# A change to a kernel

A Trainium2 kernel in raw Bass. Each change is traced through the code before it is run; then its result is given, and at the end why.

## The inputs

From the reference program:

~~~python
D_MODEL = 1024
BATCH = 1
SEQ = 256
DEPTH = 1
GRID_W = 64
MEM_LEN = 256
HG_HEADS = 8
HG_DIM = 128
HG_WIDTH = HG_HEADS * HG_DIM
HG_CHUNK = 64
NA_HEADS = 8
NA_DIM = 64
NA_WIDTH = NA_HEADS * NA_DIM
NA_KH = 8
NA_KW = 16
CA_HEADS = 4
CA_DIM = 128
CA_WIDTH = CA_HEADS * CA_DIM
N_BRANCH = 3
D_FF = 2816
CONV_W = 3
EPS = 1e-6
F_FLOOR = 1e-12
MASK_NEG = -1e30
IN_SIZES = (HG_WIDTH,) * 5 + (NA_WIDTH,) * 3 + (CA_WIDTH,) + (D_MODEL,) * N_BRANCH
IN_COLS = sum(IN_SIZES)
DEPTH_2 = 2
N_MIXERS = 2
N_RWKV_LAYERS = (DEPTH_2 + 1) // 2
N_GMLP_LAYERS = DEPTH_2 // 2
N_MEM = 256
RWKV_HEAD = 64
RWKV_HEADS = D_MODEL // RWKV_HEAD
LORA_DECAY = 64
LORA_AAA = 64
LORA_GATE = 160
GN_EPS = 64e-5
GMLP_CHUNK = 128
GMLP_WIDTH = 2 * D_MODEL
GMLP_GROUP_DIM = 128
GMLP_GROUPS = GMLP_WIDTH // GMLP_GROUP_DIM
XATTN_HEADS = 4
XATTN_HEAD_DIM = D_MODEL // XATTN_HEADS
RMS_EPS = 1e-6
_drawn_inputs = setup_inputs
def setup_inputs(seed=0):
    out = dict(first_inputs(seed))
    for name, value in second_inputs(seed + 1).items():
        if name != "x":
            out[name + "_2"] = value
    return out
def setup_inputs(seed=0):
    import zlib
    import numpy as np
    out = dict(_drawn_inputs(seed))
    spreads = {}
    factors = {'norm_mix': 3.487,
     'hg_gnorm': 4.847,
     'na_rpb': 3.557,
     'mem_norm': 8.0,
     'conv_b': 5.129,
     'mem_norm_2': 6.436,
     'xattn_norm_2': 8.0,
     'rwkv_w1_2': 4.467,
     'rwkv_w2_2': 4.595,
     'rwkv_k_k_2': 3.447,
     'rwkv_ln_b_2': 8.0,
     'gmlp_v_norm_2': 6.969,
     'ffn2_norm_2': 3.661,
     'gmlp_b_s_2': 2.883}
    for name, (base, spread) in spreads.items():
        noise = np.random.default_rng([zlib.crc32(name.encode()), seed]).standard_normal(out[name].shape)
        drawn = base * np.exp(spread * noise) if base else spread * noise
        out[name] = __import__('jax').numpy.asarray(drawn.astype(out[name].dtype))
    for name, factor in factors.items():
        out[name] = (out[name] * factor).astype(out[name].dtype)
    return out
~~~

## The kernel

This version passes the check below. Parts that the changes do not touch are left out, as marked.

~~~python
from contextlib import ExitStack
import numpy as np
import concourse.bass as bass
from concourse import mybir
F32 = mybir.dt.float32
F32R = mybir.dt.float32r
I32 = mybir.dt.int32
ALU = mybir.AluOpType
ACT = mybir.ActivationFunctionType
AX = mybir.AxisListType.X
P = 128
D = 1024
KT = D // P
T = 256
# ... lines 15 to 19 left out
NA_H, NA_D, NA_COLS, NA_WIN = 8, 64, 64, 16
CA_H, CA_D = 4, 128
XA_H, XA_D = 4, 256
RW_H, RW_D, CH = 16, 64, 64
# ... lines 24 to 37 left out
COL_EPS, COL_GN_EPS = 40, 41
PARAMS = [
# ... lines 40 to 43 left out
    ("rwkv_r_k_2", 8), ("rwkv_ln_w_2", 8), ("rwkv_ln_b_2", 8),
# ... lines 45 to 53 left out
CONSTS = ["ident", "ones", "head_ones", "causal"]
# ... lines 55 to 60 left out
SEGMENTS = [
    ("mem_k", 2, 2), ("mem_v", 2, 2), ("w_in", 40, 40), ("na_o", 4, 2), ("ca_o", 4, 2), ("hg_o", 4, 4),
    ("w_out", 4, 4), ("ffn0", 22, 33), ("ffn1", 22, 33), ("mem2_k", 4, 4), ("rw_k", 4, 4), ("lora", 0, 1),
    ("rw_r", 4, 5), ("lora2", 0, 1), ("mem2_v", 4, 4), ("rw_v", 4, 4), ("rw_o", 4, 4), ("xq0", 4, 4), ("xo0", 4, 4),
# ... lines 65 to 76 left out
OPERAND = {n: i for i, n in enumerate(
    ["mem", "mix0", "hg", "merged", "ffn0", "ffn1", "mem2", "rw_k", "rw_w", "rw_a", "rw_g", "rw_r", "lora", "rw_v",
     "rw_o", "x0", "ffn2", "ffn3", "mix2", "gm0", "gm1", "x1", "ffn4"])}
MIXED = {"rw_k": 2, "rw_w": 1, "rw_a": 4, "rw_g": 5, "rw_r": 0, "rw_v": 3}
NORM = {n: i for i, n in enumerate(
    ["mem", "mix0", "ffn0", "mem2", "ffn1", "mix1", "x0", "ffn2", "ffn3", "mix2", "x1", "ffn4", "fin2"])}
LATE = ("ffn0", "ffn1", "x0", "ffn2", "ffn3", "x1", "ffn4")
PLAIN = {n: i for i, n in enumerate(n for n in NORM if n not in LATE)}
SEM_NAMES = """
consts_in x_in mem_in mem2_in bias_in rows_in out_done piece_done high_done low_done op_high op_low u_evac
att_low zero_row inner_zero hidden_made hidden_high att_high att_gates norm_sq norm_part acc_done norm_sum
norm_var norm_std norm_out x_up gate_ready gate_scaled hidden_ready conv_mid gelu_ready dve_chain
att_scores att_max att_exp att_prob att_turned att_turned_sb att_out lb_zero lb_exp bias_ready conv_done
# ... lines 90 to 97 stand in the diff
    pass
class Link:
    def __init__(self, eng, sem):
        self.eng, self.sem, self.n, self.iv = eng, sem, 0, 0
    def __call__(self, ins):
        self.n += 1
        ins.then_inc(self.sem, 1)
# ... lines 105 to 110 left out
def build(nc, a):
    ctx = ExitStack()
    with ctx:
        def sb(name, shape):
            return ctx.enter_context(nc.sbuf_tensor(name, shape, F32))
        t = Bag()
        def both(name, pages=1):
            at = -(-nc.sbuf_base // 32) * 32
            plain = sb(name, [P, pages * FP])
# ... lines 120 to 122 left out
        t.x = sb("x", [P, FP])
        t.h, (t.h_r,) = both("h")
        t.sq, (t.sq_r,) = both("sq")
        t.work, (t.work_r,) = both("work")
        t.raw = [sb(f"raw{i}", [P, 2048]) for i in range(RAW_SLOTS)]
        t.wh = [ctx.enter_context(nc.sbuf_tensor(f"wh{i}", [P, 1024], F32R)) for i in range(PIECE_SLOTS)]
        t.wl = [ctx.enter_context(nc.sbuf_tensor(f"wl{i}", [P, 1024], F32R)) for i in range(PIECE_SLOTS)]
        t.pages, t.page_r = both("pages", N_PAGES)
        t.page = [t.pages[:, i * FP:(i + 1) * FP] for i in range(N_PAGES)]
        t.const = sb("const", [P, N_CONST])
        t.param = sb("param", [P, N_PARAM + 2 * KT])
        t.rstd = sb("rstd", [P, T])
# ... lines 135 to 140 stand in the diff
        s["raw_in"] = [ctx.enter_context(nc.semaphore(f"raw_in{i}")) for i in range(RAW_SLOTS)]
        block = ctx.enter_context(nc.Block())
        @block.sync
        def _(sp):
            load_program(sp, a, t, s)
        @block.tensor
        def _(pe):
# ... lines 148 to 157 left out
def cst(t, name, rows=P):
    return t.const[0:rows, CCOL[name]:CCOL[name] + 128]
def folded(t, name):
    return t.const[:, CCOL[name]:CCOL[name] + CH]
def par(t, name, i=0, n=1):
    c = PCOL[name] + i
    return t.param[:, c:c + n]
def tiles(ap, n=KT):
    return ap.rearrange("p (n t) -> p n t", n=n)
def load_program(sp, a, t, s):
    def load(n, slot, first=False):
        if not first:
            sp.wait_ge(s["low_done"], n * 2 - 2)
        src = a.stream[n] if isinstance(n, int) else a.stream[bass.ds(n, 1)].rearrange("a p n -> p (a n)")
        sp.dma_start(t.raw[slot][:], src).then_inc(s["raw_in"][slot], 16)
# ... lines 173 to 198 left out
def tensor_program(pe, t, s):
    ps = t.ps
# ... lines 201 to 212 left out
    def up_piece(n, bank, b, hf, act, name=None, at_=None):
# ... lines 214 to 225 left out
    def token_piece(n, bank, b, hf, act, name=None):
# ... lines 227 to 237 left out
    def up_block(n, bank, b, act, name=None):
        for hf in range(2):
            up_piece(n, bank, b, hf, act, name)
    def token_block(n, bank, b, act, name=None):
# ... lines 242 to 268 left out
    def norm_sum(name):
        parts, bank = norm_partial(t, name), 6 if name == "mem2" else 4
        for hf in range(2):
            pe.wait_ge(s["norm_part"], 2 * NORM[name] + hf + 1)
            mm = pe.matmul(ps[:, bank, 0:T], cst(t, "ones"), parts[:, hf * T:(hf + 1) * T], start=hf == 0, stop=hf == 1)
# ... lines 274 to 303 left out
        for bank in range(4, 8):
# ... lines 305 to 324 left out
    def attention(g0, heads, head, between=lambda g, stage: None):
# ... lines 326 to 336 left out
        def turn(g):
# ... lines 338 to 340 left out
            for qb in range(TB):
                for mb in range(TB):
                    mm = pe.transpose(ps[:, 6, mb * 256 + qb * P:mb * 256 + (qb + 1) * P],
                                      att_buf(t, g)[:, qb * 256 + mb * P:qb * 256 + (mb + 1) * P], cst(t, "ident"))
# ... lines 345 to 390 left out
    mem_parts = (t.page_r[2], t.page_r[1])
# ... lines 392 to 455 left out
    cross = tuple(t.page_r[5][:, c:c + half] for c in (0, half))
    half_project("ca_o", cross, 0, 1)
    for q in range(4):
        pe.wait_ge(s["hg_sq"], q + 1)
        pe.matmul(ps[:, 4 + q, :], cst(t, "ones"), t.page[6][:, q * 512:(q + 1) * 512],
                  start=True, stop=True).then_inc(s["hg_var"], 1)
    half_project("ca_o", cross, 1, 3)
    project("hg_o", (t.page_r[6], t.page_r[13]), name="hg")
    project("w_out", (t.page_r[11], t.page_r[10]), name="merged")
    ffn(0, "ffn0", "ffn0")
    ffn(1, "ffn1", "ffn1")
    mem2 = (t.page_r[5], t.page_r[6])
# ... lines 468 to 485 left out
        mm = split_mm(ps[:, 7, 0:T], [x[:, k * P:(k + 1) * P] for x in w],
                      [x[:, k * T:(k + 1) * T] for x in mix_parts(t, "rw_g")], start=k == 0, stop=k == KT - 1)
# ... lines 488 to 507 left out
    for q in range(4):
# ... lines 509 to 511 left out
        pe.matmul(ps[:, 4 + q, :], cst(t, "head_ones"), t.page[13][:, q * 512:(q + 1) * 512],
# ... lines 513 to 524 left out
    for q in range(4):
        if q == 0:
            pe.wait_ge(s["rw_bonus_in"], 1)
            pe.wait_ge(s["lora_out"], 9)
        pe.matmul(ps[:, 4 + q, :], cst(t, "head_ones"), t.work[:, q * 512:(q + 1) * 512],
                  start=True, stop=True).then_inc(s["rw_bonus_sum"], 1)
    project("mem2_v", mem2, first=2, n=2, token=True)
    def turn_tokens(q):
        src = (t.page[4], t.page[11], t.page[9])[q // 4]
        b, c0 = q % 4 // 2, q % 2 * 4
        if q == 0:
# ... lines 536 to 548 stand in the diff
        turn_tokens(q)
    project("rw_v", mix_parts(t, "rw_v"), first=2, n=2)
    for q in range(8, 12):
        turn_tokens(q)
    A, B, K, R = t.page[3], t.page[4], t.page[11], t.page[7]
    def halves(c, b):
        return [slice(c * T + (2 * b + par) * CH, c * T + (2 * b + par + 1) * CH) for par in range(2)]
    rows = (slice(0, CH), slice(CH, P))
# ... lines 557 to 565 left out
    def lower_matrices(g):
        if g == 1:
            pe.wait_ge(s["rw_t_sb"], 12)
        if g >= 2:
            pe.wait_ge(s["rw_z_sb"], inv_at(g - 2, len(LEVELS) - 2) + 1)
# ... lines 571 to 581 left out
    def invert_y(g, lv):
        bank, level, inv = 4 * (g % 2), rw_level(t, g), rw_inverse(t, g)
        if lv == 0:
            pe.wait_ge(s["rw_xx"], g + 1)
            pe.wait_ge(s["rw_plain"], 6 * (g // 2) + 2 * (g % 2) + 2)
        else:
            pe.wait_ge(s["rw_z_sb"], inv_at(g, lv - 1) + 1)
        pe.wait_ge(s["rw_lm"], inv_at(g, lv) + 1)
        for u, par, e in crossed():
# ... lines 591 to 593 left out
        mm.then_inc(s["rw_y"], 1)
    def invert_z(g, lv):
        bank, y, inv = 4 * (g % 2) + 2, rw_product(t, g), rw_inverse(t, g)
        if lv == 0:
            pe.wait_ge(s["rw_plain"], 6 * (g // 2) + 5 + g % 2)
        pe.wait_ge(s["rw_y_sb"], inv_at(g, lv) + 1)
        for turned in range(0 if lv < len(LEVELS) - 2 else 1, 2):
            for u, par, e in crossed():
                at_, x = (4 * e + u) * CH, e * 512 + 256 + u * CH
                made, kept = y[rows[par], at_:at_ + CH], inv[rows[par], x:x + CH]
                left, right = (made, kept) if turned else (kept, made)
                mm = pe.matmul(ps[rows[par], bank + e, turned * 256 + u * CH:turned * 256 + (u + 1) * CH],
                               left, right, start=True, stop=True)
        mm.then_inc(s["rw_z"], 1)
# ... lines 608 to 617 left out
    def token_cols(b, c, e):
        return slice(b * D + c * P + e * RW_D, b * D + c * P + (e + 1) * RW_D)
# ... lines 620 to 623 left out
        par, b = n_ % 2, n_ // 2
# ... lines 625 to 638 left out
        par, b = n_ % 2, n_ // 2
# ... lines 640 to 649 left out
        par, b = n_ % 2, n_ // 2
# ... lines 651 to 658 left out
        par, b = n_ % 2, n_ // 2
# ... lines 660 to 667 left out
    def read(n_, c, e, left, right):
        key = (c // 2, e)
        at_ = c % 2 * T + n_ * CH
        mm = pe.matmul(ps[rows[e], c // 2, at_:at_ + CH], left, right, start=key not in begun, stop=False,
                       skip_group_check=True)
        begun.add(key)
# ... lines 674 to 690 left out
    pe.wait_ge(s["rw_masked"], 3 * (KT // 2))
    for g in range(KT // 2):
        pe.wait_ge(s["rw_z_sb"], inv_at(g, len(LEVELS) - 2) + 1)
# ... lines 694 to 711 left out
            for p in range(2):
                push(n_, p)
    for n_ in range(1, NCH):
        mm = read_state(n_)
    mm.then_inc(s["rw_turn"], 1)
    for p in range(2):
        pe.wait_ge(s[f"rw_u_sb{p}"], NCH)
# ... lines 719 to 728 stand in the diff
                  start=True, stop=True).then_inc(s["rw_var"], 1)
    project("rw_o", (t.page_r[10], t.page_r[7]), name="rw_o")
    def memory_heads(i):
        g0 = NA_H + CA_H + XA_H * i
        def scores(h):
            pe.wait_ge(s["u_evac"], SEG[f"xq{i}"] + h + 1)
            for qb in range(TB):
# ... lines 736 to 740 left out
        def turn(h):
# ... lines 742 to 744 left out
            for qb in range(TB):
                for mb in range(TB):
                    mm = pe.transpose(ps[:, memory_bank(i, "turned", h), mb * 256 + qb * P:mb * 256 + (qb + 1) * P],
                                      memory_probs(t, h)[:, qb * 256 + mb * P:qb * 256 + (mb + 1) * P], cst(t, "ident"))
# ... lines 749 to 760 left out
    def memory_attention(i, name):
# ... lines 762 to 775 left out
        for k in range(4):
            n = SEG[f"xo{i}"] + k
            bank_free(n)
            for hf in range(2):
                w = piece(BLK[f"xo{i}"] + k, hf)
                for kk in range(4):
# ... lines 782 to 784 left out
                    for j in range(2):
                        mm = split_mm(ps[:, n % BANKS, j * T:(j + 1) * T],
                                      [x[:, kk * 256 + j * P:kk * 256 + (j + 1) * P] for x in w],
                                      [t.page_r[q][:, c * T:(c + 1) * T] for q in (2, 1)],
# ... lines 789 to 810 left out
    for q in range(4):
        n, b = SEG["gm_o"] + q, BLK["gm_o"] + 2 * q
        bank_free(n)
        for k4 in range(4):
            w = piece(b + k4 // 2, k4 % 2)
            for j in range(2):
                for kk in range(4):
# ... lines 818 to 820 left out
                    mm = split_mm(ps[:, n % BANKS, j * T:(j + 1) * T],
                                  [x[:, kk * 256 + j * P:kk * 256 + (j + 1) * P] for x in w],
                                  [t.page_r[first + k // KT][:, k % KT * T:(k % KT + 1) * T] for first in (10, 7)],
# ... lines 824 to 827 left out
    for q in range(4):
        pe.wait_ge(s["norm_part"], 2 * NORM["fin2"] + q + 1)
        mm = pe.matmul(ps[:, 4, 0:T], cst(t, "ones"), final_partial(t, q), start=q == 0, stop=q == 3)
# ... lines 831 to 842 left out
def hidden_parts(t, k):
    return t.page_r[2][:, k * 512:(k + 1) * 512], t.work_r[:, k * 512:(k + 1) * 512]
def mix_parts(t, name):
    i = mix_slot(name)
    return t.page_r[10 + i], t.page_r[1 + i]
# ... lines 848 to 876 left out
def branch_out(t, g):
# ... lines 878 to 881 left out
    return slice(0, P), t.page_r[5][:, c:c + T], t.page_r[5][:, 1024 + c:1024 + c + T]
def memory_out(t, h):
    return t.page_r[2][:, h * 512:(h + 1) * 512], t.page_r[1][:, h * 512:(h + 1) * 512]
# ... lines 885 to 910 left out
def rw_level(t, g):
    return group(t.sq[:, :], g % 2)
def rw_product(t, g):
    return group(t.sq[:, :], 2 + g % 2)
# ... lines 915 to 927 left out
def norm_table(t, s):
    x, h, seg = t.x[:, :], t.h[:, :], SEG
    up = lambda n, f: (s["x_up"], 4 * f + 2, 2)
    rows = {
# ... lines 932 to 937 left out
        "x0": (x, (s["u_evac"], seg["rw_o"] + 2, 2), ("xattn_norm_2", 0), h),
# ... lines 939 to 946 left out
def NORM_HIGH(t, name):
    return {"mem": t.page_r[2], "mem2": t.page_r[5]}.get(name, t.sq_r)
def NORM_LOW(t, name):
    return {"mem": t.page_r[1], "mem2": t.page_r[6]}.get(name, t.h_r)
def scalar_program(act, a, t, s):
    ps = t.ps
    norms = norm_table(t, s)
    f = act.activation
    def high(b, halves=(0, 1)):
# ... lines 956 to 960 left out
        for hf in halves:
            if not isinstance(b, int) or b0 >= 2:
                act.wait_ge(s["piece_done"], b * 2 + (hf - 3))
            f(t.wh[(2 * b0 + hf) % PIECE_SLOTS][:], t.raw[b0 % 2][:, hf * 1024:(hf + 1) * 1024],
              ACT.Copy).then_inc(s["high_done"], 1)
# ... lines 966 to 968 left out
    def operand_high(name, src, dst, ready, width=512):
        for q in range(4):
            c = slice(q * width, (q + 1) * width)
            ready(q)
            f(dst[:, c], src[:, c], ACT.Copy).then_inc(s["op_high"], 1)
    def operand_quarter(name, src, dst, q):
        c = slice(q * 512, (q + 1) * 512)
        act.wait_ge(s[name], q + 1)
        f(dst[:, c], src[:, c], ACT.Copy).then_inc(s["op_high"], 1)
    def norm_squares(name, dst, halves=(0, 1)):
        i = NORM[name]
        src, (sem, first, step), _, _ = norms[name]
        if i:
            act.wait_ge(s["norm_part"], 2 * i)
        for hf in halves:
            act.wait_ge(sem, first + step * hf)
            c = slice(hf * 1024, (hf + 1) * 1024)
            f(dst[:, c], src[:, c], ACT.Square).then_inc(s["norm_sq"], 1)
    def log_root(dst, src, scale, col, var_read):
        f(dst, src, ACT.Ln, scale=scale, bias=t.stat[:, col:col + 1]).then_inc(s[var_read], 1)
# ... lines 989 to 996 left out
    def joint_root(name):
# ... lines 998 to 1000 left out
        f(log, ps[:, 4, 0:T], ACT.Ln, scale=1.0 / D, bias=eps).then_inc(s["fin_log"], 1)
# ... lines 1002 to 1008 left out
        f(log2, var, ACT.Ln, scale=1.0 / D, bias=eps).then_inc(s["fin_log2"], 1)
# ... lines 1010 to 1016 left out
    def late_norm(name, prev=None):
        src, (sem, first, step), gain, _ = norms[name]
# ... lines 1019 to 1031 left out
    def take(n, bank, b, dst, func=ACT.Copy):
        act.wait_ge(s["piece_done"], b * 2 + 2)
        src = ps[:, bank, :]
        if len(dst.shape) == 3:
            src = src.rearrange("p (b c) -> p b c", b=dst.shape[1])
        f(dst, src, func).then_inc(s["u_evac"], 1)
    def take_run(seg, page, first=0, n=4, func=ACT.Copy):
# ... lines 1039 to 1055 left out
    def attention(g0, heads, scale, dst, between=lambda g, stage: None):
        def exp(g):
# ... lines 1058 to 1061 left out
            for qb in range(TB):
                c = slice(qb * 256, (qb + 1) * 256)
                src = buf[:, c] if g < NA_H else ps[:, 4 + g % 2, c]
# ... lines 1065 to 1068 left out
        for g in range(g0, g0 + heads):
# ... lines 1070 to 1075 left out
            turned, made = (x.rearrange("p (n q) -> p n q", q=P) for x in (att_turned(t, g), ps[:, 6, :]))
            f(turned, made[:, :, ::-1] if g < NA_H else made, ACT.Copy).then_inc(s["att_turned_sb"], 1)
# ... lines 1078 to 1080 left out
            f(high_, ps[rows, 7, 0:high_.shape[1]], ACT.Copy).then_inc(s["att_high"], 1)
# ... lines 1082 to 1100 left out
    def log(dst, src):
        f(dst, src, ACT.Ln).then_inc(s["hg_log"], 1)
# ... lines 1103 to 1120 left out
        page, k = (t.page[4], t.page[8], t.page[9], t.page[2])[at_ // 4 - 6], at_ % 4
# ... lines 1122 to 1155 left out
        for par, rows in enumerate(halves):
# ... lines 1157 to 1190 left out
    for q in range(4):
        c = slice(q * 512, (q + 1) * 512)
        act.wait_ge(s["hg_av"], q + 1)
        f(t.page[13][:, c], ps[:, 4 + q, :], ACT.Copy, scale=HG_D ** -0.5).then_inc(s["hg_o"], 1)
        act.wait_ge(s["hg_o"], q + 1)
        f(t.page[6][:, c], t.page[13][:, c], ACT.Square).then_inc(s["hg_sq"], 1)
    for q in range(4):
        act.wait_ge(s["hg_var"], q + 1)
        log_root(t.page[0][:, q * 512:(q + 1) * 512], ps[:, 4 + q, :], 1.0 / HG_D, COL_EPS, "hg_varsb")
# ... lines 1200 to 1204 left out
    operand_high("hg", t.page[13], t.page_r[6], lambda q: act.wait_ge(s["hg_out"], q + 1))
    highs("ca_o", 1, 1)
    for q in range(4):
        highs("hg_o", q, 1)
        if q:
            operand_quarter("merged", t.page[10], t.page_r[11], q - 1)
    operand_quarter("merged", t.page[10], t.page_r[11], 3)
    highs("w_out", n=3)
    def hidden_high(fi, st, k):
        act.wait_ge(s["hidden_made"], st + (fi * FIT + 1))
        f(hidden_parts(t, k)[0], t.work[:, k * 512:(k + 1) * 512], ACT.Copy).then_inc(s["hidden_high"], 1)
    def ffn(fi, seg, early, late, prev=None, end=lambda *step: None):
# ... lines 1217 to 1229 left out
        def two_steps(i, first=False):
            for k in range(2):
# ... lines 1232 to 1242 left out
                if fi == 1 and first and k == 1:
                    operand_high("mem2", t.page[6], t.page_r[5],
# ... lines 1245 to 1286 left out
    def blocks(seg, page, first, n=1):
# ... lines 1288 to 1306 left out
    f(t.work[64:P, T:2 * T], ps[64:P, 5, 0:T], ACT.Copy)
    for j in range(2):
        ins = f(t.work[:, (2 + j) * T:(3 + j) * T], ps[:, 6 + j, 0:T], ACT.Sigmoid)
# ... lines 1310 to 1312 left out
    def take_read(k):
        n = SEG["rw_r"] + k
        act.wait_ge(s["piece_done"], 2 * (BLK["rw_r"] + 1 + k) + (1 if k == 0 else 2))
        f(t.page[7][:, k * 512:(k + 1) * 512], ps[:, n % BANKS, :], ACT.Copy).then_inc(s["u_evac"], 1)
# ... lines 1317 to 1326 left out
    for q in range(4):
        c = slice(q * 512, (q + 1) * 512)
        act.wait_ge(s["rw_kk"], q + 1)
        f(t.page[13][:, c], t.page[4][:, c], ACT.Square).then_inc(s["rw_kk2"], 1)
# ... lines 1331 to 1334 left out
    f(t.page[3], t.page[3], ACT.Exp, scale=-RATE).then_inc(s["rw_exp"], 1)
    f(t.page[11], t.page[2], ACT.Exp, scale=RATE).then_inc(s["rw_exp"], 1)
    f(t.page[2], t.page[2], ACT.Exp, scale=-RATE).then_inc(s["rw_exp"], 1)
    highs("rw_r", 3, 1)
    take_read(2)
    for q in range(4):
        c = slice(q * 512, (q + 1) * 512)
        act.wait_ge(s["rw_kkfloor"], q + 1)
        f(t.page[13][:, c], t.page[13][:, c], ACT.Ln).then_inc(s["rw_kkln"], 1)
# ... lines 1344 to 1353 left out
    f(t.page[13][:, 0:1024].rearrange("p (a b) -> p a b", a=2), ps[:, 4:6, :], ACT.Copy)
    f(t.page[13][:, 1024:].rearrange("p (a b) -> p a b", a=2), ps[:, 6:8, :], ACT.Copy).then_inc(s["lora_out"], 1)
    memory_values(0)
    act.wait_ge(s["rw_mix"], 4 * len(MIXED))
    for q in range(4):
        c = slice(q * 512, (q + 1) * 512)
        act.wait_ge(s["rw_bonus_sum"], q + 1)
        f(t.page[0][:, c], ps[:, 4 + q, :], ACT.Copy).then_inc(s["rw_bonus_sb"], 1)
    memory_values(2)
    def take_turned(first, n):
        for q in range(first, first + n):
# ... lines 1365 to 1367 left out
            f(dst[:, b * D + half * 512:b * D + (half + 1) * 512], ps[:, 4 + q % 4, :], ACT.Copy).then_inc(s["rw_t_sb"], 1)
# ... lines 1369 to 1372 left out
    def plain(made, g, bank, col, page):
        act.wait_ge(s[made], g + 1)
        f(group(page, g).rearrange("p (e n) -> p e n", e=2), ps[:, bank:bank + 2, col:col + 256],
          ACT.Copy).then_inc(s["rw_plain"], 1)
    for g0 in range(0, KT // 2, 2):
# ... lines 1378 to 1382 left out
        for lv in range(len(LEVELS) - 1):
            for g in (g0, g0 + 1):
                bank = 4 * (g % 2)
                act.wait_ge(s["rw_y"], inv_at(g, lv) + 1)
                f(rw_product(t, g).rearrange("p (e n) -> p e n", e=2), ps[:, bank:bank + 2, 0:256],
                  ACT.Copy).then_inc(s["rw_y_sb"], 1)
    for n_ in range(NCH):
        b, po = n_ // 2, slice(CH * (n_ % 2), CH * (n_ % 2 + 1))
        act.wait_ge(s["rw_rhs1"], n_ + 1)
        f(rw_rhs(t)[po, 512:1024].rearrange("p (e n) -> p e n", e=2), ps[po, 2:4, b * 256:(b + 1) * 256],
# ... lines 1393 to 1407 stand in the diff
        log_root(t.page[2][:, c], ps[:, 4 + q, :], 1.0 / RW_D, COL_GN_EPS, "rw_varsb")
    for q in range(4):
# ... lines 1410 to 1415 stand in the diff
        g0 = NA_H + CA_H + XA_H * i
        def exp(h):
            act.wait_ge(s["att_max"], g0 + h + 1)
            for qb in range(TB):
                c, st = slice(qb * 256, (qb + 1) * 256), memory_stat(h) + qb
                ins = f(memory_probs(t, h)[:, c], ps[:, memory_bank(i, "score", h), c], ACT.Exp,
                        bias=t.stat[:, st + 2:st + 3], scale=XA_D ** -0.5, accum_out=t.stat[:, st + 4:st + 5])
            ins.then_inc(s["att_exp"], 1)
        def turned(h):
            act.wait_ge(s["att_turned"], g0 + h + 1)
            f(memory_turned(t, h), ps[:, memory_bank(i, "turned", h), :], ACT.Copy).then_inc(s["att_turned_sb"], 1)
        def out(h):
            act.wait_ge(s["att_out"], g0 + h + 1)
            f(memory_out(t, h)[0], ps[:, memory_bank(i, "out", h), :], ACT.Copy).then_inc(s["att_high"], 1)
# ... lines 1430 to 1449 left out
    memory_attention(0, BLK["rw_o"] + 3)
# ... lines 1451 to 1455 left out
    for k in range(8):
# ... lines 1457 to 1460 left out
        for b in range(TB):
            ins = f(t.work[:, b * 256:(b + 1) * 256], t.page[2 + b][:, c], ACT.Square,
                    accum_out=t.stat[:, 16 + 2 * k + b:17 + 2 * k + b])
        ins.then_inc(s["gm_vnorm"], 1)
    f(t.stat[:, 42:43], t.stat[:, COL_EPS:COL_EPS + 1], ACT.Sqrt)
    act.wait_ge(s["gm_vvar"], 1)
    f(t.stat[:, 34:36], t.stat[:, 34:36], ACT.Sqrt).then_inc(s["gm_vstd"], 1)
    act.wait_ge(s["gm_vstd"], 1)
    for q in range(4):
        c = slice(q * 512, (q + 1) * 512)
        f(t.page[3][:, c], t.page[3][:, c], ACT.Copy, scale=t.stat[:, 35:36]).then_inc(s["gm_vout1"], 1)
    for page in range(2):
        operand_high(f"gm{page}", t.page[7 + page], t.page_r[10 + page],
# ... lines 1474 to 1477 left out
    for q in range(4):
        c = slice(q * 512, (q + 1) * 512)
        act.wait_ge(s["x_up"], 4 * 4 + q + 1)
        f(t.sq[:, c], t.x[:, c], ACT.Square).then_inc(s["norm_sq"], 1)
    norm_root("fin2")
    act.wait_ge(s["out_done"], 4 * 16)
def vector_program(dve, t, s):
    ps = t.ps
    norms = norm_table(t, s)
    link = Link(dve, s["dve_chain"])
    ts, tt, stt = dve.tensor_scalar, dve.tensor_tensor, dve.scalar_tensor_tensor
# ... lines 1489 to 1505 left out
    def operand_low(name, src, high, dst, width=512):
        for q in range(4):
            c = slice(q * width, (q + 1) * width)
            dve.wait_ge(s["op_high"], 4 * OPERAND[name] + q + 1)
            tt(dst[:, c], src[:, c], high[:, c].bitcast(F32), ALU.subtract).then_inc(s["op_low"], 1)
    def operand_quarter(name, src, high, dst, q):
        c = slice(q * 512, (q + 1) * 512)
        dve.wait_ge(s["op_high"], 4 * OPERAND[name] + q + 1)
        tt(dst[:, c], src[:, c], high[:, c].bitcast(F32), ALU.subtract).then_inc(s["op_low"], 1)
    def norm_parts(name, squares, halves=(0, 1)):
        for hf in halves:
            dve.wait_ge(s["norm_sq"], 2 * NORM[name] + hf + 1)
            dve.tensor_reduce(norm_partial(t, name)[:, hf * T:(hf + 1) * T],
                              squares[:, hf * 1024:(hf + 1) * 1024].rearrange("p (k t) -> p t k", k=4), AX,
                              ALU.add).then_inc(s["norm_part"], 1)
    def norm_scale(name, rstd=None):
        src, _, gain, dst = norms[name]
        dve.wait_ge(s["norm_std"], NORM[name] + 1)
        for k in range(KT):
            c = slice(k * T, (k + 1) * T)
            stt(dst[:, c], src[:, c], par(t, gain[0], gain[1] + k), t.rstd[:] if rstd is None else rstd,
                ALU.mult, ALU.mult).then_inc(s["norm_out"], 1)
        if name in OPERAND and rstd is None:
            operand_low(name, dst, NORM_HIGH(t, name), NORM_LOW(t, name))
    def norm(name, prev=None):
        norm_parts(name, t.sq)
# ... lines 1532 to 1534 left out
    def late_quarters(name, quarters):
        src, _, gain, _ = norms[name]
        if gain[0] == "gain_fin":
            dve.wait_ge(s["fin_gain"], 1)
        for q in quarters:
            dve.wait_ge(s["op_high"], 4 * OPERAND[name] + q + 1)
            for k in (2 * q, 2 * q + 1):
                c = slice(k * T, (k + 1) * T)
                ins = stt(t.h_r[:, c], src[:, c], par(t, gain[0], gain[1] + k), t.sq_r[:, c].bitcast(F32),
# ... lines 1544 to 1555 left out
    def residual(seg, first=0, n=4, then=None):
        for k in range(first, first + n):
# ... lines 1558 to 1564 left out
            tt(t.x[:, c], ps[:, n_ % BANKS, :], t.x[:, c], ALU.add).then_inc(s["u_evac"], 1)
            if then and k == 3:
                late_quarters(then, (2,))
    def ffn_residual(f_, scale, then=None, after=None):
        for q in range(4):
            c = slice(q * 512, (q + 1) * 512)
            dve.wait_ge(s["acc_done"], 4 * f_ + q + 1)
            stt(t.x[:, c], ps[:, 4 + q, :], scale, t.x[:, c], ALU.mult, ALU.add).then_inc(s["x_up"], 1)
# ... lines 1573 to 1576 left out
    def attention(g0, heads, scale, dst, between=None):
        def pre(g):
            st = (g % 2) * 8
            blocks = lambda ap: ap.rearrange("p (b m) -> p b m", b=TB)
            src, drawn = blocks(ps[:, 4 + g % 2, :]), scale(g)
            dve.wait_ge(s["att_scores"], g + 1)
            if g < NA_H:
# ... lines 1584 to 1587 left out
                made, drawn = blocks(att_buf(t, g)), 1.0
                bias = t.pages[:, 14 * FP:16 * FP].rearrange("p (b m) -> p b m", b=TB)[:, :, g * 256:(g + 1) * 256]
                link(stt(made, src, scale(g), bias, ALU.mult, ALU.add))
                src = made
            link(dve.tensor_reduce(t.stat[:, st:st + 2], src, AX, ALU.max))
            ts(t.stat[:, st + 2:st + 4], t.stat[:, st:st + 2], -drawn, None,
# ... lines 1594 to 1599 left out
        for g in range(g0, g0 + heads):
# ... lines 1601 to 1604 left out
            link(dve.reciprocal(t.stat[:, st + 6:st + 8], t.stat[:, st + 4:st + 6]))
            for qb in range(TB):
                c = slice(qb * 256, (qb + 1) * 256)
                ins = ts(buf[:, c], buf[:, c], t.stat[:, st + 6 + qb:st + 7 + qb], None, ALU.mult)
# ... lines 1609 to 1616 left out
    norm_parts("mem", t.sq)
# ... lines 1618 to 1624 left out
    link(dve.reciprocal(t.lb[:, 32:48], t.lb[:, 16:32]))
    link(tt(t.lb[:, 16:32], t.lb[:, 16:32], t.lb[:, 32:48], ALU.mult))
    link(tt(t.lb[:, 0:16], t.lb[:, 16:32], t.lb[:, 16:32], ALU.subtract))
    link(ts(t.lb[:, 0:16], t.lb[:, 0:16], 0.0, 1.0, ALU.max, ALU.min))
    link(ts(t.lb[:, 16:32], t.lb[:, 0:16], -1.0, 1.0, ALU.mult, ALU.add))
    norm_parts("mix0", t.sq)
# ... lines 1631 to 1635 left out
    def forget(d):
        dve.wait_ge(s["u_evac"], SEG["w_in"] + 4 * (d + 1))
        fp = t.page[11 + d]
        for h in range(HG_H):
            c = slice(h * T, (h + 1) * T)
            ins = ts(fp[:, c], fp[:, c], t.lb[:, 16 + 8 * d + h:17 + 8 * d + h], t.lb[:, 8 * d + h:8 * d + h + 1],
                     ALU.mult, ALU.add)
        link(ins)
        ts(fp, fp, F_FLOOR, None, ALU.max).then_inc(s["hg_floor"], 1)
# ... lines 1645 to 1670 left out
    tt(t.page[2], t.page[2], t.page[3], ALU.add).then_inc(s["hg_ksum"], 1)
# ... lines 1672 to 1680 left out
    def expo(i):
# ... lines 1682 to 1687 left out
        if level == 128:
# ... lines 1689 to 1696 left out
            tt(eg[:, :, 0], eg[:, :, 0], tf(1), ALU.add)
            tt(eg[:, :, 3], eg[:, :, 3], tb(2), ALU.add)
            tt(eh[:, :, 0], cb[:, :, 0], tb(1), ALU.add)
            dve.tensor_copy(eh[:, :, 1], cb[:, :, 1])
            dve.tensor_copy(eh[:, :, 2], cf[:, :, 2])
            tt(eh[:, :, 3], cf[:, :, 3], tf(2), ALU.add).then_inc(s["hg_expo"], 1)
# ... lines 1703 to 1728 left out
    def gated(m):
        seg, gate = (("na_o", 8), ("ca_o", 9))[m // 2]
        dve.wait_ge(s["att_gates"], m // 2 + 1)
        for k in (m % 2 * 2, m % 2 * 2 + 1):
# ... lines 1733 to 1738 left out
            if seg == "ca_o":
                link(tt(t.page[10][:, c], t.page[10][:, c], t.work[:, c], ALU.add))
# ... lines 1741 to 1773 left out
    for q in range(4):
        c = slice(q * 512, (q + 1) * 512)
        dve.wait_ge(s["hg_std"], q + 1)
        link(tt(t.page[13][:, c], t.page[13][:, c], t.page[0][:, c], ALU.mult))
        stt(t.page[13][:, c], t.page[13][:, c], par(t, "hg_gnorm"), t.page[4][:, c],
            ALU.mult, ALU.mult).then_inc(s["hg_out"], 1)
    lows("ca_o", n=1)
    operand_low("hg", t.page[13], t.page_r[6], t.page_r[13])
# ... lines 1782 to 1784 left out
    for k in range(4):
# ... lines 1786 to 1791 left out
        tt(t.page[10][:, c], t.page[10][:, c], t.work[:, c], ALU.add).then_inc(s["merged"], 1)
        if k:
            operand_quarter("merged", t.page[10], t.page_r[11], t.page_r[10], k - 1)
    operand_quarter("merged", t.page[10], t.page_r[11], t.page_r[10], 3)
# ... lines 1796 to 1803 left out
    def joint_norm(name):
# ... lines 1805 to 1809 left out
        tt(log2, log2, log, ALU.add).then_inc(s["fin_logs"], 1)
    def first_norm():
        std = fin_tiles(t)[4]
        dve.wait_ge(s["fin_std"], 1)
        for k in range(KT):
            c = slice(k * T, (k + 1) * T)
            ins = stt(t.x[:, c], t.x[:, c], par(t, "norm_final", k), std, ALU.mult, ALU.mult)
        link(ins)
    def ffn(fi, seg, early, step, links, prev=None, end=lambda st, k: None):
# ... lines 1819 to 1830 left out
        def two_steps(i):
            for k in range(2):
# ... lines 1833 to 1846 left out
                if fi == 1 and k == 1:
                    operand_low("mem2", t.page[6], t.page_r[5], t.page_r[6])
# ... lines 1849 to 1851 left out
        with dve.Fori(0, last - 1) as i:
            link.loop(i, 2 * links)
            two_steps(i + 1)
        link.end(last - 1)
# ... lines 1856 to 1863 left out
    def conv_taps(st, tile, k, half):
        dve.wait_ge(s["conv_mid"], st * 2 + (half + 1))
        for tap in (0, 2):
            for j in (2 * half, 2 * half + 1):
# ... lines 1868 to 1872 left out
                ins = stt(o, i_, w, o, ALU.mult, ALU.add)
            link(ins)
# ... lines 1875 to 1885 left out
    def swiglu(fi, seg, prev=None, then=None, after=None):
# ... lines 1887 to 1892 left out
        def step(st, tile, k):
            gate = t.work[:, 1024 + k * 512:1536 + k * 512]
            dve.wait_ge(s["gate_ready"], st + ((fi - 1) * FIT + 1))
            link(scaled(gate, gate.rearrange("p (n t) -> p n t", n=2), 2))
# ... lines 1897 to 1905 left out
    norm_parts("mix1", t.sq)
# ... lines 1907 to 1913 left out
    link(ts(d3[:, :, 0:1], h3[:, :, 0:1], -1.0, None, ALU.mult))
    def mixed(name):
        high_, low_ = mix_parts(t, name)
        plain = t.page[1 + mix_slot(name)]
        for k in range(KT):
            c = slice(k * T, (k + 1) * T)
            ins = stt(plain[:, c], t.page[0][:, c], par(t, "rwkv_mu_2", 8 * MIXED[name] + k), t.h[:, c],
                      ALU.mult, ALU.add)
            if k % 2:
# ... lines 1923 to 1928 stand in the diff
    for k, name in enumerate(("rw_w", "rw_a", "rw_g")):
        mixed(name)
        lows("rw_k", k, 1)
    lows("rw_k", 3, 1)
    dve.wait_ge(s["piece_done"], 2 * BLK["lora"])
    mixed("rw_r")
    lows("lora", n=1)
    dve.wait_ge(s["u_evac"], SEG["rw_k"] + 4)
    dve.wait_ge(s["piece_done"], 2 * BLK["lora"] + 3)
    for k in range(KT):
        c = slice(k * T, (k + 1) * T)
        ins = ts(t.page[4][:, c], t.page[8][:, c], par(t, "rwkv_k_k_2", k), None, ALU.mult)
        if k % 2:
            ins.then_inc(s["rw_kk"], 1)
    operand_low("lora", t.work[:, 0:1024], t.sq_r[:, 0:1024], t.work_r[:, 0:1024], 256)
    lows("rw_r", 0, 1)
    for k in range(KT):
# ... lines 1946 to 1948 left out
        ins = dve.tensor_tensor_scan(t.page[2][:, c], reset, t.page[11][:, c], 0.0, ALU.mult, ALU.add)
    link(ins)
# ... lines 1951 to 1954 left out
    for half in range(2):
        for k in range(4):
            c = slice((4 * half + k) * T, (4 * half + k + 1) * T)
            ins = ts(spare[:, k * T:(k + 1) * T], t.page[12][:, c], 1.0, par(t, "rwkv_k_a_2", 4 * half + k),
                     ALU.subtract, ALU.mult)
        link(ins)
        for k in range(4):
            c = slice((4 * half + k) * T, (4 * half + k + 1) * T)
            ins = stt(t.page[8][:, c], spare[:, k * T:(k + 1) * T], 1.0, t.page[8][:, c], ALU.add, ALU.mult)
        link(ins)
    lows("rw_r", 2, 1)
    for q in range(4):
        dve.wait_ge(s["rw_kksum"], q + 1)
        ts(t.page[13][:, q * 512:(q + 1) * 512], ps[:, 4 + q, :], 1e-24, None, ALU.max).then_inc(s["rw_kkfloor"], 1)
# ... lines 1969 to 1972 left out
        ins = tt(t.page[4][:, c], t.page[4][:, c], t.page[13][:, c], ALU.mult)
# ... lines 1974 to 1977 left out
    link(tt(t.page[4], t.page[4], t.page[12], ALU.mult))
# ... lines 1979 to 1985 left out
    for k in range(KT):
        c = slice(k * T, (k + 1) * T)
        ins = stt(t.work[:, c], t.page[7][:, c], par(t, "rwkv_r_k_2", k), t.page[8][:, c], ALU.mult, ALU.mult)
# ... lines 1989 to 1999 left out
    def made(bank, j):
# ... lines 2001 to 2003 left out
    def first_inverse(g):
        bank, lower, inv = 4 * (g % 2) + 2, rw_lower(t, g), rw_inverse(t, g)
        part = inv.rearrange("p (e k n j) -> p e k n j", e=2, k=2, j=CH)
        dve.wait_ge(s["rw_lx"], g + 1)
        tt(view(lower), made(bank, 0), mask("strict"), ALU.mult).then_inc(s["rw_lt"], 1)
        tt(part[:, :, 0], made(bank, 1), mask("lower1"), ALU.mult).then_inc(s["rw_lx_read"], 1)
        dve.wait_ge(s["rw_lt"], g + 1)
        link(tt(part[:, :, 1], view(lower), mask("upper1"), ALU.mult))
# ... lines 2012 to 2014 left out
    for g0 in range(0, KT // 2, 2):
# ... lines 2016 to 2021 left out
        for lv in range(len(LEVELS) - 1):
            for g in (g0, g0 + 1):
# ... lines 2024 to 2026 left out
                dve.wait_ge(s["rw_z"], inv_at(g, lv) + 1)
                tt(inv, inv, ps[:, bank:bank + 2, at_:], ALU.subtract).then_inc(s["rw_z_sb"], 1)
    def new_state(n_, p):
# ... lines 2030 to 2034 left out
        if n_:
            link(tt(out, gained, rw_state(t, n_)[:, cols], ALU.add))
        tt(blocks(out), blocks(out if n_ else gained), pc, ALU.mult).then_inc(s[f"rw_s{p}"], 1)
    for n_ in range(NCH):
        b, po = n_ // 2, slice(CH * (n_ % 2), CH * (n_ % 2 + 1))
        dve.wait_ge(s["rw_rhs0"], n_ + 1)
        ts(rw_rhs(t)[po, 0:512].rearrange("p (e n) -> p e n", e=2), ps[po, 0:2, b * 256:(b + 1) * 256],
           -1.0, None, ALU.mult).then_inc(s["rw_rhs_sb0"], 1)
        dve.wait_ge(s["rw_u0"], n_ + 1)
        dve.tensor_copy(t.page[4][po, b * D:b * D + 512], ps[po, 4, :]).then_inc(s["rw_u_sb0"], 1)
# ... lines 2045 to 2066 stand in the diff
        def top(h):
            st = memory_stat(h)
            dve.wait_ge(s["att_scores"], g0 + h + 1)
            link(dve.tensor_reduce(t.stat[:, st:st + 2],
                                   ps[:, memory_bank(i, "score", h), :].rearrange("p (b m) -> p b m", b=TB), AX, ALU.max))
            ts(t.stat[:, st + 2:st + 4], t.stat[:, st:st + 2], -XA_D ** -0.5, None, ALU.mult).then_inc(s["att_max"], 1)
        def probs(h):
            st, buf = memory_stat(h), memory_probs(t, h)
            dve.wait_ge(s["att_exp"], g0 + h + 1)
            link(dve.reciprocal(t.stat[:, st + 6:st + 8], t.stat[:, st + 4:st + 6]))
            for qb in range(TB):
                c = slice(qb * 256, (qb + 1) * 256)
                ins = ts(buf[:, c], buf[:, c], t.stat[:, st + 6 + qb:st + 7 + qb], None, ALU.mult)
# ... lines 2080 to 2111 left out
    memory_attention(0, "ffn2", BLK["rw_o"] + 3)
# ... lines 2113 to 2115 left out
    dve.wait_ge(s["rows_in"], 32)
    cols = lambda ap: ap.rearrange("p (g c) -> p g c", g=GM_G)
    tt(cols(t.page[4]), cols(t.page[9]), cst(t, "causal").unsqueeze(1).broadcast_to([P, GM_G, P]),
# ... lines 2119 to 2122 left out
    link(dve.tensor_reduce(t.stat[:, 32:34], t.stat[:, 16:32].rearrange("p (k b) -> p b k", b=TB), AX, ALU.add))
    link(ts(t.stat[:, 34:36], t.stat[:, 32:34], 1.0 / GM_W, EPS, ALU.mult, ALU.add))
    dve.reciprocal(t.stat[:, 34:36], t.stat[:, 34:36]).then_inc(s["gm_vvar"], 1)
    dve.wait_ge(s["gm_vstd"], 1)
    for q in range(4):
        c = slice(q * 512, (q + 1) * 512)
        ts(t.page[2][:, c], t.page[2][:, c], t.stat[:, 34:35], None, ALU.mult).then_inc(s["gm_vout0"], 1)
    for q in range(8):
        dve.wait_ge(s["gm_mix"], q + 1)
        tmp = t.work[:, (q % 2) * 512:(q % 2 + 1) * 512]
        for g in (2 * q, 2 * q + 1):
# ... lines 2134 to 2136 left out
            ins = stt(both_(tmp[:, c]), both_(ps[:, 4 + q % 2, c]), par(t, "gmlp_v_norm_2", g), bias, ALU.mult, ALU.add)
        link(ins)
        tt(t.pages[:, 7 * FP + q * 512:7 * FP + (q + 1) * 512], tmp, t.pages[:, q * 512:(q + 1) * 512],
           ALU.mult).then_inc(s["gm_mixed"], 1)
    for page in range(2):
        operand_low(f"gm{page}", t.page[7 + page], t.page_r[10 + page], t.page_r[7 + page])
    for q in range(4):
# ... lines 2144 to 2146 left out
        tt(t.x[:, c], ps[:, (SEG["gm_o"] + q) % BANKS, :], t.x[:, c], ALU.add).then_inc(s["u_evac"], 1)
    late_quarters("x1", (0, 1, 2))
    memory_attention(1, "ffn4", BLK["gm_o"] + 7)
    def final_part(q):
        dve.wait_ge(s["norm_sq"], 2 * NORM["fin2"] + q + 1)
        tt(final_partial(t, q), t.sq[:, 2 * q * T:(2 * q + 1) * T], t.sq[:, (2 * q + 1) * T:(2 * q + 2) * T],
           ALU.add).then_inc(s["norm_part"], 1)
# ... lines 2154 to 2156 left out
def pool_program(pool, t, s):
    for col, value in ((COL_EPS, EPS), (COL_GN_EPS, GN_EPS)):
        pool.memset(t.stat[:, col:col + 1], value)
# ... lines 2160 to 2162 left out
    for page in (14, 15):
        table = t.page[page].rearrange("p (n c) -> p n c", c=NA_COLS)
        window = t.const[:, C_WINDOW:C_WINDOW + NA_COLS].unsqueeze(1).broadcast_to([P, 32, NA_COLS])
        pool.tensor_tensor(table, table, window, ALU.add).then_inc(s["bias_ready"], 1)
# ... lines 2167 to 2177 left out
    def masked(page, g, name, ready):
        pool.wait_ge(s["rw_plain"], ready)
        matrix = wide(group(page, g))
        pool.tensor_tensor(matrix, matrix, mask(name), ALU.mult).then_inc(s["rw_masked"], 1)
    for g0 in range(0, KT // 2, 2):
        done = 3 * g0
        for lv in range(len(LEVELS) - 1):
            for g in (g0, g0 + 1):
                if lv == 0:
                    pool.wait_ge(s["rw_lt"], g + 1)
                else:
                    pool.wait_ge(s["rw_y"], inv_at(g, lv - 1) + 1)
                m = LEVELS[len(LEVELS) - 2 - lv]
                pool.tensor_tensor(wide(rw_level(t, g)), wide(rw_lower(t, g)), mask(f"upper{m}"),
                                   ALU.mult).then_inc(s["rw_lm"], 1)
# ... lines 2193 to 2201 left out
def constants():
# ... lines 2203 to 2209 left out
    put("ident", r == c)
    put("ones", np.ones((P, P)))
    put("head_ones", r // RW_D == c // RW_D)
# ... lines 2213 to 2243 left out
def weight_stream(i):
# ... lines 2245 to 2258 left out
    parts = {
# ... lines 2260 to 2265 left out
        "lora": lora_a, "lora2": lora_c, "rw_o": k_blocks(i["rwkv_w_o_2"][0]),
# ... lines 2267 to 2302 left out
    a.stream, a.params, a.consts, a.mix_weights = (ap[f"in_{n}"] for n in ("stream", "params", "consts", "gmlp_w"))
    a.x_t, a.mem_t, a.mem2_t, a.bias_window, a.out = ap["in_x"], ap["in_mem"], ap["in_mem2"], bias_window, out
    a.bias_rows = ap["in_gmlp_b"].rearrange("(o g) c -> o (g c)", o=1).broadcast_to([P, GM_W])
# ... lines 2306 to 2308 left out
~~~

## The check

Each version is built for the chip and then run in the instruction-level simulator with its race detector on. The run must end, and the outputs must be finite and agree with the reference within bounds. A version can fail by a data race, a semaphore race, a deadlock, NaN or inf, wrong values, a read of memory that it has not written, or a refusal by the build. The simulator fills memory that was never written with NaN and refuses most reads of bytes that still belong to an earlier tile.

## Change 1, to the kernel above

~~~diff
--- before.py
+++ after.py
@@ -90,8 +90,8 @@
 hg_silu hg_floor hg_keys hg_ksum hg_ready hg_log rw_kk lora_mm gm_vvar hg_expo hg_exp hg_gh hg_sc hg_taken hg_kept hg_joined hg_av
 hg_o hg_sq hg_var hg_varsb hg_std hg_out merged lora_mid lora_out rw_mix rw_kk2 rw_kksum rw_kkfloor
 rw_kkln rw_kkvar rw_kkn rw_bonus_in rw_bonus_sum rw_bonus_sb rw_cum rw_exp rw_dec rw_t rw_t_sb rw_lx rw_mb rw_rk rw_lt rw_lx_read rw_xx
-rw_plain rw_masked rw_lm rw_y rw_y_sb rw_z rw_z_sb rw_rhs0 rw_rhs1 rw_rhs_sb0 rw_rhs_sb1 rw_u0 rw_u1 rw_u_sb0 rw_u_sb1
-rw_ds0 rw_ds1 rw_s0 rw_s1 rw_turn rw_yt rw_yt_sb rw_mean rw_cent rw_sq rw_var rw_varsb
+rw_plain rw_masked rw_lm rw_y rw_y_sb rw_z rw_z_sb rw_rhs0 rw_rhs1 rw_rhs_sb0 rw_rhs_sb1 rw_u0 rw_u1 rw_u_sb0 rw_u_sb1 rw_centre
+rw_ds0 rw_ds1 rw_s0 rw_s1 rw_turn rw_yt rw_sq rw_var rw_varsb
 rw_std rw_out fin_gain fin_log fin_inv fin_log2 fin_logs fin_std gm_vnorm gm_vstd gm_vout0 gm_vout1 gm_mask gm_mix gm_mixed
 """.split()
 class Bag:
@@ -135,6 +135,7 @@
         t.stat = sb("stat", [P, 48])
         t.lb = sb("lb", [P, 48])
         t.pc = sb("pc", [P, KT * NCH])
+        t.centre = sb("centre", [P, P])
         t.zrow = ctx.enter_context(nc.sbuf_tensor("zrow", [P, P], mybir.dt.bfloat16))
         t.ps = ctx.enter_context(nc.psum_tensor("ps", [P, 8, 512], F32))
         s = {n: ctx.enter_context(nc.semaphore(n)) for n in SEM_NAMES}
@@ -536,13 +537,18 @@
             pe.wait_ge(s["rw_dec"], 1)
         if q == 8:
             pe.wait_ge(s["u_evac"], SEG["rw_v"] + 4)
+            pe.wait_ge(s["rw_centre"], 1)
         if q < 4:
             pe.wait_ge(s["rw_bonus_sb"], q + 1)
         else:
             pe.wait_ge(s["rw_t_sb"], q - 3)
         for c in range(4):
-            mm = pe.transpose(ps[:, 4 + q % 4, c * P:(c + 1) * P],
-                              src[:, (c0 + c) * T + b * P:(c0 + c) * T + (b + 1) * P], cst(t, "ident"))
+            made = ps[:, 4 + q % 4, c * P:(c + 1) * P]
+            tokens = src[:, (c0 + c) * T + b * P:(c0 + c) * T + (b + 1) * P]
+            if q >= 8:
+                mm = pe.matmul(made, tokens, t.centre[:], start=True, stop=True)
+            else:
+                mm = pe.transpose(made, tokens, cst(t, "ident"))
         mm.then_inc(s["rw_t"], 1)
     project("rw_v", mix_parts(t, "rw_v"), n=2, name="rw_v")
     for q in range(8):
@@ -719,10 +725,6 @@
     for turn in range(2):
         pe.wait_ge(s["rw_turn"], turn + 1)
         read_tokens(turn).then_inc(s["rw_yt" if turn else "rw_turn"], 1)
-    for q in range(4):
-        pe.wait_ge(s["rw_yt_sb"], q + 1)
-        pe.matmul(ps[:, 4 + q, :], cst(t, "head_ones"), t.page[8][:, q * 512:(q + 1) * 512],
-                  start=True, stop=True).then_inc(s["rw_mean"], 1)
     for q in range(4):
         pe.wait_ge(s["rw_sq"], q + 1)
         pe.matmul(ps[:, 4 + q, :], cst(t, "head_ones"), t.sq[:, q * 512:(q + 1) * 512],
@@ -1393,15 +1395,10 @@
           ACT.Copy, scale=-1.0).then_inc(s["rw_rhs_sb1"], 1)
         act.wait_ge(s["rw_u1"], n_ + 1)
         f(t.page[4][po, b * D + 512:(b + 1) * D], ps[po, 5, :], ACT.Copy).then_inc(s["rw_u_sb1"], 1)
+    f(t.stat[:, 42:43], t.stat[:, COL_EPS:COL_EPS + 1], ACT.Ln)
     act.wait_ge(s["rw_yt"], 1)
-    act.dma_start(t.page[5], a.bias_rows).then_inc(s["rows_in"], 16)
-    act.dma_start(t.page[9], a.mix_weights).then_inc(s["rows_in"], 16)
-    for q in range(4):
-        f(t.page[8][:, q * 512:(q + 1) * 512], ps[:, q, :], ACT.Copy).then_inc(s["rw_yt_sb"], 1)
-    for q in range(4):
-        c = slice(q * 512, (q + 1) * 512)
-        act.wait_ge(s["rw_cent"], q + 1)
-        f(t.sq[:, c], t.page[8][:, c], ACT.Square).then_inc(s["rw_sq"], 1)
+    for q in range(4):
+        f(t.sq[:, q * 512:(q + 1) * 512], ps[:, q, :], ACT.Square).then_inc(s["rw_sq"], 1)
     for q in range(4):
         c = slice(q * 512, (q + 1) * 512)
         act.wait_ge(s["rw_var"], q + 1)
@@ -1410,6 +1407,8 @@
         c = slice(q * 512, (q + 1) * 512)
         act.wait_ge(s["rw_varsb"], q + 1)
         f(t.page[2][:, c], t.page[2][:, c], ACT.Exp, scale=-0.5).then_inc(s["rw_std"], 1)
+    act.dma_start(t.page[5], a.bias_rows).then_inc(s["rows_in"], 16)
+    act.dma_start(t.page[9], a.mix_weights).then_inc(s["rows_in"], 16)
     operand_high("rw_o", t.page[7], t.page_r[10], lambda q: act.wait_ge(s["rw_out"], q + 1))
     highs("rw_o", n=3)
     def memory_heads(i):
@@ -1923,6 +1922,7 @@
                 ins.then_inc(s["rw_mix"], 1)
         operand_low(name, plain, high_, low_)
     mixed("rw_k")
+    stt(t.centre[:], cst(t, "head_ones"), -1.0 / RW_D, cst(t, "ident"), ALU.mult, ALU.add).then_inc(s["rw_centre"], 1)
     lows("mem2_k", 2, 2)
     link(dve.memset(t.work[64:P, 0:T], 0.0))
     dve.memset(t.work[0:64, T:2 * T], 0.0).then_inc(s["inner_zero"], 1)
@@ -2045,22 +2045,26 @@
         if n_ < NCH - 1:
             new_state(n_, 0)
             new_state(n_, 1)
-    for q in range(4):
-        c = slice(q * 512, (q + 1) * 512)
-        dve.wait_ge(s["rw_mean"], q + 1)
-        stt(t.page[8][:, c], ps[:, 4 + q, :], -1.0 / RW_D, t.page[8][:, c], ALU.mult, ALU.add).then_inc(s["rw_cent"], 1)
-    for q in range(4):
+    for k in range(KT):
+        c = slice(k * T, (k + 1) * T)
+        ins = stt(t.page[0][:, c], t.page[0][:, c], par(t, "rwkv_ln_b_2", k), t.page[13][:, c], ALU.add, ALU.mult)
+    link(ins)
+    dve.wait_ge(s["rw_yt"], 1)
+    for k in range(KT):
+        c = slice(k * T, (k + 1) * T)
+        ins = stt(t.page[8][:, c], ps[:, k // 2, k % 2 * T:(k % 2 + 1) * T], par(t, "rwkv_ln_w_2", k), t.page[13][:, c],
+                  ALU.mult, ALU.mult)
+    link(ins)
+    def normed(q):
         c = slice(q * 512, (q + 1) * 512)
         dve.wait_ge(s["rw_std"], q + 1)
         link(tt(t.page[8][:, c], t.page[8][:, c], t.page[2][:, c], ALU.mult))
-        for k in (2 * q, 2 * q + 1):
-            ck = slice(k * T, (k + 1) * T)
-            ins = ts(t.page[8][:, ck], t.page[8][:, ck], par(t, "rwkv_ln_w_2", k), par(t, "rwkv_ln_b_2", k),
-                     ALU.mult, ALU.add)
-        link(ins)
-        link(tt(t.page[8][:, c], t.page[8][:, c], t.page[0][:, c], ALU.add))
-        tt(t.page[7][:, c], t.page[8][:, c], t.page[13][:, c], ALU.mult).then_inc(s["rw_out"], 1)
-    operand_low("rw_o", t.page[7], t.page_r[10], t.page_r[7])
+        tt(t.page[7][:, c], t.page[8][:, c], t.page[0][:, c], ALU.add).then_inc(s["rw_out"], 1)
+    for q in range(4):
+        normed(q)
+        if q:
+            operand_quarter("rw_o", t.page[7], t.page_r[10], t.page_r[7], q - 1)
+    operand_quarter("rw_o", t.page[7], t.page_r[10], t.page_r[7], 3)
     residual("rw_o", then="x0")
     def memory_heads(i, query):
         g0 = NA_H + CA_H + XA_H * i
~~~

### Trace

1. Hunks in order.
 - Semaphores: `rw_yt_sb rw_mean rw_cent` leave, `rw_centre` enters.
 - New SBUF tensor `t.centre` [128,128] F32, 512 B per partition.
 - PE `turn_tokens`: for q 8..11 a matmul with `t.centre` replaces the transpose; banks 4..7; new wait on `rw_centre`.
 - PE: the mean matmuls (banks 4..7, page 8) go.
 - ACT: dummy Ln into `t.stat[:, 42:43]`; Square of banks 0..3 straight into `t.sq`; the page 8 copies go.
 - ACT: the two DMAs into pages 5 and 9 move behind the `rw_std` loop.
 - DVE: `stt` writes `t.centre`.
 - DVE: page 0 becomes (page 0 + ln_b) * page 13; page 8 is made from banks 0..3; `normed` and `operand_quarter` interleave into pages 7 and 10.

2. Semaphore names. Does any printed line still use a removed one? The mean matmuls, the centring loop and the ACT copies are all deleted with their waits. `rw_sq`, `rw_var`, `rw_varsb`, `rw_std` and `rw_out` remain listed. The number of semaphores falls by two.

3. `t.centre` = head_ones * (-1/64) + ident, one DVE `stt` with both inputs at partition 0 and a float immediate. Is `const` loaded for DVE? Earlier DVE norm scaling waits `norm_std`, which follows PE matmuls that read `cst(t, "ones")`, so the constants have landed. The writer increments `rw_centre`, and PE waits for 1 at q == 8, before the first read. Growth is 512 B; the total cannot be formed from the printed constants.

4. The matmul: `tokens` is [128 channels, 128 tokens] as lhsT, `t.centre` the moving operand, so the output is tokens x channels, the same shape as the transpose gave. For q=8, src is `t.page[9]`, b=0, c0=0; q=10 gives b=1, c0=0; q=11 gives b=1, c0=4. Four matmuls with `start=True, stop=True` share bank 4+q%4. Does one clear another's result? The Trainium skill's page on PSUM says that first_mm clears bits, not data, and none of these four accumulates. Each 128-column result stays. Both operands are F32, as in the existing head_ones matmuls.

5. Is centring v enough? The recurrence is linear in v per value column; keys, decays and inverses do not mix value columns. With a zero initial state, the output's mean over the 64 value channels is the mean of the v part, so centred v gives centred y. The squares then sum to 64 * variance, and `log_root` scales by `1.0 / RW_D`. `centre` leaves page 9 itself alone, so the bonus does not have to take centred values through it; the line that forms the bonus product is left out.

6. DVE algebra. Page 0 = (bonus + ln_b) * gate. Page 8 = y * ln_w * gate. `normed` gives page 8 * page 2 + page 0, which is (y * rstd * ln_w + ln_b + bonus) * gate, equal to the old result. k=0 takes bank 0 columns 0:256; k=3 bank 1 columns 256:512; k=7 bank 3 columns 256:512. One input of each is in PSUM, which is legal.
 The early page 13 read: PE waits `lora_out` 9 before overwriting banks 4..7 that the page 13 copies read, and DVE has since waited on PE's `rw_rhs0`. Ordered.

7. ACT dummy: it reads `COL_EPS`, already used as a bias, and writes column 42, whose next printed writer is another ACT dummy. Ln of 1e-6 is finite. `t.sq` is overwritten after `rw_yt`, when PE's reads of levels and products are complete. This closes.

8. Banks 0..3 after `rw_yt`. The writes are ordered, but who reads?
 ACT: `act.wait_ge(s["rw_yt"], 1)` then `f(t.sq[...], ps[:, q, :], ACT.Square)` for q 0..3.
 DVE: `dve.wait_ge(s["rw_yt"], 1)` then `stt(t.page[8][:, c], ps[:, k // 2, ...], ...)` for k 0..7.
 Is there any wait between the two streams? ACT increments `rw_sq`, which only PE waits on here. DVE's next wait on ACT is `rw_std`, after all eight reads. ACT waits on nothing from DVE before its four Squares. So both engines are released by one increment and walk banks 0, 1, 2, 3 in the same order over all 128 partitions: ACT one bank per instruction, DVE one bank per two instructions.
 The Trainium skill's PSUM page says that two engines on one bank and quadrant at once collide, ScalarE-read with VectorE-read included, and that colliding reads mostly return wrong data. It does not arbitrate.
 In the old code ACT alone read banks 0..3, and DVE read banks 4..7 after `rw_mean`. That separation is gone.

9. Is the overlap likely? On DVE eight `stt` over page 0 stand before the wait, issued during PE's final reads. ACT's dummy also stands before its wait. If DVE is still busy when `rw_yt` arrives, it starts a little later, but ACT still has four 512-column Squares and DVE eight 256-column reads. Nothing keeps ACT's bank q and DVE's bank k//2 apart. As a plain memory race two reads of equal bytes would be harmless; as a bank conflict they are not ordered.

10. Later overwriting of banks 0..3 by `rw_o`: its operand highs follow `rw_out`, which follows DVE's `link(ins)` after the page 8 reads; ACT's Squares precede on its own queue. Closed. Banks 4..7 for `rw_var`: PE waited `rw_u_sb0` and `rw_u_sb1` for `NCH`, and the mean that used to sit there is gone.

11. `operand_quarter`: DVE does normed(0), normed(1), quarter 0. Quarter 0 waits op_high 4*OPERAND+1, which ACT gives after `rw_out` 1. ACT's `rw_std` loop needs nothing from DVE's quarters. The last call is quarter 3; four `op_low` increments come in the old order. No cycle.

12. The DMAs: page 5 and page 9 are filled later than before, and the printed DVE wait `rows_in` 32 still precedes the use. PE's reads of page 9 ended before `rw_yt`. Closed.

13. Weighing. Mathematics, counts, lifetimes and progress close. The one open place is step 8: ScalarE and VectorE read PSUM banks 0..3 together with no order between them, which the PSUM page counts as a bank collision, reads included. The forecast is a PSUM bank conflict there; the doubt is whether the detector counts two reads. If it does not, the version should pass.

Verdict before the run: it fails with a data race (chance of passing: 45 in 100).

### Result

The version failed with a data race.

~~~text
PsumBankConflict: PSUM bank conflict (core 0): Activation READ(ps) and the earlier DVE READ(ps) both use PSUM bank 0, partitions 0-31, and nothing orders them: the earlier instruction is DVE instruction #1020 and engine Activation is only synchronized with DVE instructions through #1010.
Prior Instruction I-16137 : DVE TensorScalarPtr out=[dt.float32@pages_set+16640:[[32768, 128], [1, 256]]] in=[dt.float32@ps_set+256:[[4096, 128], [1, 256]], dt.float32@param_set+394:[[441, 128], [1, 1]], dt.float32@pages_set+26880:[[32768, 128], [1, 256]]] op0=AluOpType.mult reverse0=False op1=AluOpType.mult reverse1=False apply_transpose=False is_tensor_scalar_addr=False is_scalar_tensor_tensor=True is_tensor_tensor_scan=False negate_second_output=False 
Current Instruction I-13210 : ACT Activation wait:S[rw_yt]>=1 out=[dt.float32@sq_set:[[2048, 128], [1, 512]]] in=[dt.float32@ps_set:[[4096, 128], [1, 512]], 0, 1, 0] func=ActivationFunctionType.Square  update:S[rw_sq]++1
~~~

## Trying a fix

Step 8 found this. The ACT line is the `rw_sq` Square of bank 0; the DVE line, output offset 16640 = 8 * 2048 + 256, is the page 8 `stt` at k=1, reading bank 0 from column 256. DVE needs each bank's `rw_sq` count before reading it.

~~~diff
--- before.py
+++ after.py
@@ -2050,6 +2050,7 @@
         ins = stt(t.page[0][:, c], t.page[0][:, c], par(t, "rwkv_ln_b_2", k), t.page[13][:, c], ALU.add, ALU.mult)
     link(ins)
-    dve.wait_ge(s["rw_yt"], 1)
     for k in range(KT):
+        if k % 2 == 0:
+            dve.wait_ge(s["rw_sq"], k // 2 + 1)
         c = slice(k * T, (k + 1) * T)
         ins = stt(t.page[8][:, c], ps[:, k // 2, k % 2 * T:(k % 2 + 1) * T], par(t, "rwkv_ln_w_2", k), t.page[13][:, c],
~~~

Square q is the increment q + 1 of `rw_sq`, so DVE enters bank q only after ACT has left it, while ACT moves on to other banks. `rw_yt` is implied, since ACT waits for it first. The Squares need nothing from DVE's later work, so no cycle arises, and no space or count changes. The remaining risk is a second fault in the moved DMAs or the centring that the stopped run had not reached. Chance of passing: 88 in 100.

The patched version passed the check.

The run confirms that DVE's reads of banks 0 to 3 are now ordered behind ACT's Squares, and that the moved DMAs and the centring hide no second fault in the simulator; the patched version was not run on a chip. It cures the fault bank by bank, and every part of the change stays. It gives up only DVE's freedom to read a bank before ACT has squared it.

## Why change 1 failed

The rule, stated by the message and by the Trainium skill's PSUM page: two engines may not use one bank and quadrant at once, two reads included. Before the change ACT alone copied banks 0 to 3 to page 8, and DVE read banks 4 to 7 after `rw_mean`. A chip would be harmed when the reads overlap: that page measures an error status and mostly wrong data for colliding ScalarE and VectorE reads.

The trace in hindsight. Step 8 decided it. Step 1 has one slip: DVE's `operand_quarter` writes only page 7 and reads page 10, which ACT fills through `operand_high`. Step 13's doubt, "whether the detector counts two reads", is settled: the message reports READ against READ. The algebra of steps 5 and 6 agrees with the passing run, since the patched version differs from the failing one only in DVE's waits. Step 5 notes rightly that the line forming the bonus product is left out; step 7's "when PE's reads of levels and products are complete" also rests partly on left-out lines.

To carry over. When a change lets a second engine read a PSUM bank that another engine also reads, check that a chain of waits, direct or through other engines, orders the two readers; a shared wait on the producer does not order them, and two reads of one bank and quadrant collide when they overlap.
